# A change to a kernel

A Trainium2 kernel in Tile for eight cores. Each change is traced through the code before it is run; then its result is given, and at the end why.

## The inputs

From the reference program:

~~~python
D_MODEL = 2048
BATCH = 1
SEQ = 1024
DEPTH = 1
CHUNK = 64
HEAD_DIM = 64
N_HEADS = 16
N_KV_HEADS = 2
GROUP = N_HEADS // N_KV_HEADS
ATTN_WIDTH = N_HEADS * HEAD_DIM
KV_WIDTH = N_KV_HEADS * HEAD_DIM
WINDOW = 128
WINDOW_CHUNKS = WINDOW // CHUNK
BAND = WINDOW_CHUNKS * CHUNK
N_BUCKETS = 32
MAX_DISTANCE = 128
CONV_WIDTH = D_MODEL // 2
CONV_K = 3
D_MIX = ATTN_WIDTH + CONV_WIDTH
SPLIT_SIZES = (ATTN_WIDTH, KV_WIDTH, KV_WIDTH, ATTN_WIDTH,
               CONV_WIDTH, CONV_WIDTH, CONV_WIDTH, CONV_WIDTH)
SPLIT_POINTS = tuple(int(s) for s in np.cumsum(SPLIT_SIZES)[:-1])
IN_COLS = int(sum(SPLIT_SIZES))
EPS = 1e-6
NEG = -1e30
kernel_name = "hymba_swa_sink_shortconv_t5bias"
_drawn_inputs = setup_float32
def setup_float32(seed: int = 0) -> dict:
    key = jax.random.key(0)
    ks = jax.random.split(key, 9)
    f32 = jnp.float32
    x = jax.random.normal(ks[0], (BATCH, SEQ, D_MODEL), f32)
    norm_w = 1.0 + 0.02 * jax.random.normal(ks[1], (DEPTH, D_MODEL), f32)
    w_in = jax.random.normal(ks[2], (DEPTH, D_MODEL, IN_COLS), f32) * D_MODEL ** -0.5
    sinks = jax.random.normal(ks[3], (DEPTH, N_HEADS), f32)
    conv_w = jax.random.normal(ks[4], (DEPTH, CONV_K, CONV_WIDTH), f32) * CONV_K ** -0.5
    conv_b = 0.01 * jax.random.normal(ks[5], (DEPTH, CONV_WIDTH), f32)
    w_out = jax.random.normal(ks[6], (DEPTH, D_MIX, D_MODEL), f32) * D_MIX ** -0.5
    rel_bias = 0.5 * jax.random.normal(ks[7], (N_BUCKETS, N_HEADS), f32)
    final_norm_w = 1.0 + 0.02 * jax.random.normal(ks[8], (D_MODEL,), f32)
    return {"x": x, "norm_w": norm_w, "w_in": w_in, "sinks": sinks,
            "conv_w": conv_w, "conv_b": conv_b, "w_out": w_out,
            "rel_bias": rel_bias, "final_norm_w": final_norm_w}
def setup_float32(seed=0):
    import zlib
    import numpy as np
    out = dict(_drawn_inputs(seed))
    spreads = {}
    factors = {'norm_w': 3.449, 'sinks': 64.0, 'conv_b': 61.587, 'final_norm_w': 8.186, 'rel_bias': 5.706}
    for name, (base, spread) in spreads.items():
        noise = np.random.default_rng([zlib.crc32(name.encode()), seed]).standard_normal(out[name].shape)
        drawn = base * np.exp(spread * noise) if base else spread * noise
        out[name] = __import__('jax').numpy.asarray(drawn.astype(out[name].dtype))
    for name, factor in factors.items():
        out[name] = (out[name] * factor).astype(out[name].dtype)
    return out
def setup_inputs():
    return {k: jnp.asarray(v).astype(jnp.bfloat16) for k, v in setup_float32(0).items()}
~~~

## The kernel

This version passes the check below.

~~~python
import math
import numpy as np
import concourse.bass as bass
import concourse.tile as tile
from concourse import mybir
from concourse.masks import make_identity
from concourse.libnrt import PhysicalAddress, get_dma_mask_from_physical, logical_to_physical_core_id
from concourse.kernels.custom_comms.operand import DstId, remote_transfer
BF = mybir.dt.bfloat16
F32 = mybir.dt.float32
ALU = mybir.AluOpType
ACTF = mybir.ActivationFunctionType
AX = mybir.AxisListType
D = 2048
KT = 16
HALO = 64
TOK = 512
EPS = 1e-6
NEG8 = -8e30
def input_shard_spec():
    q = ("core_b", "hbm")
    return {
        "w_out": (None, None, q),
        "sinks": (None, q),
        "conv_w": (None, None, q),
        "conv_b": (None, q),
        "rel_bias": (None, q),
        "final_norm_w": (q,),
    }
def _onehot():
    rel = np.arange(192) - 127
    n = -rel
    half, me = 16, 8
    ret = (n < 0).astype(np.int32) * half
    n = np.abs(n)
    nf = np.maximum(n, 1).astype(np.float32)
    large = me + (np.log(nf / me) / math.log(128 / me) * (half - me)).astype(np.int32)
    large = np.minimum(large, half - 1)
    b = ret + np.where(n < me, n, large).astype(np.int32)
    e = np.zeros((32, 192), np.float32)
    e[b, np.arange(192)] = 8.0
    return e
HALF_GROUP = 4
ENGINES = 16
def _routes(parity):
    phys = [logical_to_physical_core_id(lg, parity, trn_type="TRN2") for lg in range(128)]
    table = {}
    for lg, ps in enumerate(phys):
        chip = lg - lg % 8
        rank = lg % 8
        first = chip + rank - rank % 4
        taken, group = 0, []
        for r in range(first, first + 4):
            pd = phys[r]
            free = get_dma_mask_from_physical(ps, pd) & ~taken
            eng = [e for e in range(ENGINES) if free >> e & 1][:4]
            assert len(eng) == 4
            m = sum(1 << e for e in eng)
            taken |= m
            group.append((pd, m))
        root = phys[chip]
        table[ps] = (rank, group, (root, get_dma_mask_from_physical(ps, root)))
    return table
def kernel(tc, ins, outs):
    nc = tc.nc
    x, w_in = ins["x"], ins["w_in"]
    out = outs[0]
    ET = mybir.EngineType
    routes = [_routes(0), _routes(1)]
    with (
        tc.sbuf_pool(name="sb", bufs=1) as sb,
        tc.sbuf_pool(name="wk", bufs=2) as wk,
        tc.psum_pool(name="ps", bufs=1) as ps,
        tc.tile_pool(name="dr", bufs=1, space=bass.MemoryType.DRAM) as dr,
        tc.manual_schedule(engines={ET.PE, ET.SP, ET.DVE, ET.Activation, ET.Pool}),
    ):
        warm = sb.tile([128, 512], BF, name="warm")
        nc.vector.memset(warm[:], 0.0)
        wps = ps.tile([128, 512], F32, tag="b7", name="wps")
        for _ in range(9):
            nc.tensor.matmul(wps[:], warm[:, 0:128], warm[:], start=True, stop=True)
        params = sb.tile([24, 128], BF, name="params")
        nc.scalar.dma_start(out=params[0:16, :], in_=ins["norm_w"][0].rearrange("(a b) -> a b", a=16))
        nc.scalar.dma_start(out=params[16:22, :], in_=ins["conv_w"][0].rearrange("t (a b) -> (t a) b", a=2))
        nc.scalar.dma_start(out=params[22:24, :], in_=ins["conv_b"][0].rearrange("(a b) -> a b", a=2))
        ident = sb.tile([128, 128], BF, name="ident")
        make_identity(nc, ident[:])
        pid_sp = nc.sync.partition_id()
        half_sp, cq_sp = pid_sp // 4, pid_sp % 4
        pid_g = nc.gpsimd.partition_id()
        cq_g = pid_g % 4
        pid_v = nc.vector.partition_id()
        half_v, cq_v = pid_v // 4, pid_v % 4
        xT = sb.tile([128, KT, HALO + TOK], BF, name="xT")
        Wkv = sb.tile([128, KT, 256], BF, tag="wA", name="Wkv")
        Wq = sb.tile([128, KT, 256], BF, tag="wB", name="Wq")
        Wg = sb.tile([128, KT, 2, 256], BF, tag="wC", name="Wg")
        Wc = sb.tile([128, KT, 3, 256], BF, name="Wc")
        wv = w_in[0].rearrange("(k p) c -> p k c", p=128)
        w5 = w_in[0][:, 1280:6400].rearrange("(k p) (s c) -> p k s c", p=128, s=5)
        csl = bass.ds(cq_sp * 256, 256)
        cslg = bass.ds(cq_g * 256, 256)
        ks = [(0, 1), (1, 2), (2, 4), (4, 8), (8, 12), (12, 16)]
        def load_x(k0, k1):
            nc.sync.dma_start_transpose(
                out=xT[:, k0:k1, HALO:], in_=x[0][bass.ds(half_sp * 512, 512), 128 * k0 : 128 * k1]
            )
        def load_kv(eng, k0, k1):
            eng.dma_start(out=Wkv[:, k0:k1, :], in_=wv[:, k0:k1, 1024:1280])
        load_kv(nc.scalar, 0, 4)
        relb = sb.tile([32, 4], BF, name="relb")
        nc.scalar.dma_start(out=relb[:], in_=ins["rel_bias"][:, :])
        eh = nc.inline_tensor(_onehot(), name="t5_onehot")
        eh_sb = sb.tile([32, 192], F32, name="eh_sb")
        nc.scalar.dma_start(out=eh_sb[:], in_=eh[:, :])
        sink = sb.tile([128, 2], BF, name="sink")
        for gi, (k0, k1) in enumerate(ks):
            if k1 - k0 == 1:
                nc.gpsimd.dma_start(out=Wg[:, k0, :, :], in_=w5[:, k0, 0:5:4, cslg])
            else:
                for s in range(2):
                    nc.gpsimd.dma_start(out=Wg[:, k0:k1, s, :], in_=w5[:, k0:k1, 4 * s, cslg])
            if gi == 1:
                identf = sb.tile([128, 128], F32, name="identf")
                make_identity(nc, identf[:])
        for h in range(2):
            src = ins["sinks"][0].rearrange("(p h) -> h p", h=2)[h : h + 1, :]
            nc.gpsimd.dma_start(out=sink[64 * h : 64 * h + 64, :], in_=src.to_broadcast([64, 2]))
        ones = sb.tile([128, 2], F32, name="ones")
        nc.vector.memset(ones[:], 1.0)
        mhalf = sb.tile([128, 8], F32, name="mhalf")
        nc.vector.memset(mhalf[:], -0.5)
        epsb = sb.tile([128, 1], F32, name="epsb")
        nc.vector.memset(epsb[:], EPS)
        flags = sb.tile([128, 4], F32, name="flags")
        nc.vector.memset(flags[:, 0:1], 0.0)
        nc.vector.memset(flags[:, 1:2], 1.0)
        nc.vector.memset(flags[:, 2:3], NEG8)
        nc.vector.memset(flags[:, 3:4], 0.0)
        keep = sb.tile([128, 1], F32, name="keep")
        nc.vector.tensor_copy(keep[:], flags[:, bass.ds(half_v, 1)])
        negm = sb.tile([128, 1], F32, name="negm")
        nc.vector.tensor_copy(negm[:], flags[:, bass.ds(half_v + 2, 1)])
        pT_ps = ps.tile([128, 24], BF, tag="b7", name="pT_ps")
        nc.tensor.transpose(pT_ps[:], params[:], ident[0:24, 0:24])
        pT = sb.tile([128, 24], F32, name="pT")
        nc.vector.tensor_copy(pT[:], pT_ps[:])
        for gi, (k0, k1) in enumerate(ks):
            load_x(k0, k1)
            nc.sync.dma_start(out=Wq[:, k0:k1, :], in_=wv[:, k0:k1, csl])
            if k0 >= 4:
                load_kv(nc.sync, k0, k1)
            if gi == 4:
                nc.sync.dma_start_transpose(out=xT[:, :, 0:HALO], in_=x[0][bass.ds(half_sp * 448, 64), :])
        relf = sb.tile([32, 4], F32, name="relf")
        t_sb = sb.tile([4, 192], BF, name="t_sb")
        xs0 = sb.tile([128, 2, HALO + TOK], BF, name="xs0")
        xs = [xs0[:, k] if k < 2 else xT[:, k] for k in range(KT)]
        acc = sb.tile([128, HALO + TOK], F32, name="acc")
        wkv = sb.tile([128, KT, 2, 64], BF, name="wkv")
        P1 = [ps.tile([128, TOK], F32, tag=f"b{i}", name=f"p1_{i}") for i in range(7)]
        def lhs1(i, k):
            if i == 0:
                return wkv[:, k, :, :].rearrange("p a b -> p (a b)")
            j = (i - 1) % 2
            if i < 3:
                return Wq[:, k, 128 * j : 128 * j + 128]
            return Wg[:, k, (i - 3) // 2, 128 * j : 128 * j + 128]
        def mm1(i, k):
            nc.tensor.matmul(P1[i][:], lhs1(i, k), xs[k][:, HALO:], start=(k == 0), stop=(k == KT - 1))
        sqs = {}
        def square(k):
            sq = wk.tile([128, TOK], F32, tag="w0", name="sq")
            nc.scalar.activation(sq[:], xT[:, k, HALO:], ACTF.Square)
            sqs[k] = sq
        def scale(k):
            nc.vector.tensor_scalar(xs[k][:, HALO:], xT[:, k, HALO:], pT[:, k : k + 1], None, op0=ALU.mult)
        def accum(k):
            if k == 0:
                nc.vector.tensor_copy(acc[:, HALO:], sqs[k][:])
            else:
                nc.vector.tensor_add(acc[:, HALO:], acc[:, HALO:], sqs[k][:])
        for k0, k1 in [(0, 4)] + ks[3:]:
            nc.vector.tensor_copy(
                wkv[:, k0:k1, :, :],
                Wkv[:, k0:k1, :].rearrange("p k (s h c) -> p k s h c", s=2, h=2)[:, :, :, bass.ds(cq_v // 2, 1), :].rearrange("p k s o c -> p k s (o c)"),
            )
            for k in range(k0, k1):
                square(k)
                scale(k)
                if k >= 1:
                    accum(k - 1)
                if k < 12:
                    for i in (1, 2, 0, 3, 4, 5, 6):
                        mm1(i, k)
                if k == 3:
                    nc.vector.tensor_copy(relf[:], relb[:])
                    t_ps = ps.tile([4, 192], F32, tag="b7", name="t_ps")
                    nc.tensor.matmul(t_ps[:], relf[:], eh_sb[:], start=True, stop=True)
                    nc.vector.tensor_copy(t_sb[:], t_ps[:])
        accum(KT - 1)
        sqh = sb.tile([128, KT, HALO], F32, name="sqh")
        nc.scalar.activation(sqh[:], xT[:, :, 0:HALO], ACTF.Square)
        nc.vector.tensor_tensor(
            xs0[:, :, 0:HALO], xT[:, 0:2, 0:HALO], pT[:, 0:2].unsqueeze(2).to_broadcast([128, 2, HALO]), op=ALU.mult
        )
        nc.vector.tensor_reduce(acc[:, 0:HALO], sqh[:].rearrange("p k t -> p t k"), axis=AX.X, op=ALU.add)
        nc.vector.tensor_tensor(
            xT[:, 2:, 0:HALO], xT[:, 2:, 0:HALO], pT[:, 2:KT].unsqueeze(2).to_broadcast([128, KT - 2, HALO]), op=ALU.mult
        )
        scr = dr.tile([4, 64, 192], BF, name="scr")
        nc.sync.dma_start(out=scr[:], in_=t_sb[:].unsqueeze(1).to_broadcast([4, 64, 192]))
        def load_c(s, k0, k1):
            nc.sync.dma_start(out=Wc[:, k0:k1, s, :], in_=w5[:, k0:k1, 1 + s, csl])
        for k0, k1 in ((0, 8), (8, 16)):
            load_c(0, k0, k1)
        bias = sb.tile([128, 2, 2, 128], BF, name="bias")
        sf = scr[:].rearrange("h i u -> h (i u)")
        for p in range(2):
            for h in range(2):
                src = sf[2 * p + h : 2 * p + h + 1, 63 : 63 + 64 * 191].rearrange("o (i u) -> (o i) u", u=191)[:, 0:128]
                nc.sync.dma_start(out=bias[64 * h : 64 * h + 64, 0, p, :], in_=src)
        for s in (1, 2):
            for k0, k1 in ((0, 8), (8, 16)):
                load_c(s, k0, k1)
        wo = sb.tile([128, KT, 512], BF, name="wo")
        nc.sync.dma_start(out=wo[:], in_=ins["w_out"][0].rearrange("(k p) c -> p k c", p=128))
        xres = sb.tile([128, 4, 512], BF, name="xres")
        nc.sync.dma_start(
            out=xres[:],
            in_=x[0][bass.ds(half_sp * 512, 512), bass.ds(cq_sp * 512, 512)].rearrange("(t p) c -> p t c", p=128),
        )
        fw = sb.tile([128, 512], BF, name="fw")
        nc.sync.dma_start(out=fw[:], in_=ins["final_norm_w"].rearrange("(a b) -> a b", a=1).to_broadcast([128, 512]))
        st = ps.tile([128, 8], F32, tag="b7", name="st")
        blk = [HALO, HALO + 128, HALO + 256, HALO + 384, 0]
        for j, b in enumerate(blk):
            nc.tensor.matmul(st[:, j : j + 1], acc[:, b : b + 128], ones[:, 0:1], start=True, stop=True, skip_group_check=True)
        r = sb.tile([128, 5], F32, name="r")
        nc.vector.tensor_scalar(r[:], st[:, 0:5], 1.0 / D, EPS, op0=ALU.mult, op1=ALU.add)
        nc.gpsimd.tensor_tensor(r[:], r[:], mhalf[:, 0:5], op=ALU.pow)
        bias0 = sb.tile([128, 2, 2, 128], BF, name="bias0")
        nc.vector.tensor_copy(bias[:, 1, :, :], bias[:, 0, :, :])
        nc.vector.tensor_copy(bias0[:], bias[:])
        nc.vector.tensor_scalar(bias0[:, 0, :, 0:64], bias[:, 0, :, 0:64], negm[:], None, op0=ALU.add)
        sinkf = sb.tile([128, 2], F32, name="sinkf")
        nc.vector.tensor_copy(sinkf[:], sink[:])
        for i in (0, 1):
            for k in range(12, KT):
                mm1(i, k)
        RB = sb.tile([128, HALO + TOK], F32, name="RB")
        RBp = ps.tile([128, TOK], F32, tag="b7", name="RBp")
        for j in range(4):
            nc.tensor.matmul(RBp[:, 128 * j : 128 * j + 128], r[:, j : j + 1].to_broadcast([128, 128]), identf[:], start=True, stop=True, skip_group_check=True)
        nc.scalar.copy(RB[:, HALO:], RBp[:])
        for k in range(12, KT):
            mm1(2, k)
        hb = ps.tile([128, 2, HALO], F32, tag="b7", name="hb")
        nc.tensor.matmul(hb[:, 0, :], r[:, 4:5].to_broadcast([128, 128]), identf[:, 0:HALO], start=True, stop=True, skip_group_check=True)
        for k in range(KT):
            nc.tensor.matmul(hb[:, 1, :], lhs1(0, k), xs[k][:, 0:HALO], start=(k == 0), stop=(k == KT - 1), skip_group_check=True)
        nc.scalar.copy(RB[:, 0:HALO], hb[:, 0, :])
        for i in (3, 4, 5, 6):
            for k in range(12, KT):
                mm1(i, k)
        kvT = sb.tile([128, HALO + TOK], BF, name="kvT")
        kT2 = sb.tile([128, HALO + TOK], BF, name="kT2")
        nc.vector.tensor_mul(kvT[:, HALO:], P1[0][:], RB[:, HALO:])
        qT = []
        for p in range(2):
            t = sb.tile([128, TOK], BF, name=f"qT{p}")
            nc.vector.tensor_mul(t[:], P1[1 + p][:], RB[:, HALO:])
            qT.append(t)
        nc.vector.tensor_mul(kvT[:, 0:HALO], hb[:, 1, :], RB[:, 0:HALO])
        nc.scalar.copy(kT2[64:128, :], kvT[0:64, :])
        sg = [sb.tile([128, TOK], BF, name=f"sg{i}") for i in range(4)]
        gss = {}
        def presilu(i):
            gs = wk.tile([128, TOK], F32, tag=f"gs{i % 2}", name="gs")
            nc.vector.tensor_mul(gs[:], P1[3 + i][:], RB[:, HALO:])
            th = sb.tile([128, TOK], F32, name=f"th{i}")
            nc.scalar.activation(th[:], gs[:], ACTF.Tanh, scale=0.5)
            gss[i] = (gs, th)
        def gate(i):
            gs, th = gss[i]
            nc.vector.scalar_tensor_tensor(sg[i][:], th[:], 1.0, gs[:], op0=ALU.add, op1=ALU.mult)
        RB2 = sb.tile([128, HALO + TOK], F32, name="RB2")
        yr = [
            sb.tile([128, 8, 516], BF, tag="wA", name="yr0"),
            sb.tile([128, 8, 516], BF, tag="wB", name="yr1"),
        ]
        yr23 = sb.tile([128, 2, 8, 516], BF, tag="wC", name="yr23")
        nc.gpsimd.memset(yr[0][:], 0.0)
        nc.gpsimd.memset(yr[1][:], 0.0)
        nc.gpsimd.memset(yr23[:], 0.0)
        yv = [yr[0][:], yr[1][:], yr23[:, 0], yr23[:, 1]]
        ysend = sb.tile([128, 4, 516], BF, name="ysend")
        nc.gpsimd.memset(ysend[:, :, 512:516], 0.0)
        v_sb = sb.tile([128, 8, 64], BF, name="v_sb")
        PT = sb.tile([128, 16, 128], BF, name="PT")
        sst = {}
        def scores(s, bank):
            S = ps.tile([128, 2, 2, 128], F32, tag=bank, name="S")
            bt = bias0 if s == 0 else bias
            nc.tensor.matmul(S[:], ident[:], bt[:], start=True, stop=False, skip_group_check=True)
            for c in range(2):
                n = 2 * s + c
                for p in range(2):
                    for h in range(2):
                        r_ = slice(64 * h, 64 * h + 64)
                        kt = kvT if h == 0 else kT2
                        nc.tensor.matmul(
                            S[r_, c, p, :], qT[p][r_, 64 * n : 64 * n + 64], kt[r_, 64 * n : 64 * n + 128],
                            start=False, stop=True, skip_group_check=True,
                        )
            sst[s] = S
        def smax(s):
            S = sst[s]
            mx = wk.tile([128, 2, 2], F32, name="mx")
            nc.vector.tensor_reduce(mx[:], S[:], axis=AX.X, op=ALU.max)
            mm = wk.tile([128, 2, 2], F32, name="mm")
            nc.vector.scalar_tensor_tensor(
                mm[:], mx[:], 0.125, sinkf[:].unsqueeze(1).to_broadcast([128, 2, 2]), op0=ALU.mult, op1=ALU.max
            )
            nm = wk.tile([128, 2, 2], F32, name="nm")
            nc.vector.tensor_scalar(nm[:], mm[:], -1.0, None, op0=ALU.mult)
            sd = wk.tile([128, 2, 2], F32, name="sd")
            nc.vector.tensor_tensor(sd[:], sinkf[:].unsqueeze(1).to_broadcast([128, 2, 2]), mm[:], op=ALU.subtract)
            es = sb.tile([128, 2, 2], F32, name=f"es{s}")
            den = sb.tile([128, 2, 2], F32, name=f"den{s}")
            E = wk.tile([128, 2, 2, 128], F32, tag="w0", name="E")
            for c in range(2):
                for p in range(2):
                    nc.scalar.activation(
                        E[:, c, p, :], S[:, c, p, :], ACTF.Exp, scale=0.125,
                        bias=nm[:, c, p : p + 1], accum_out=den[:, c, p : p + 1],
                    )
            nc.scalar.activation(es[:], sd[:], ACTF.Exp)
            sst[s] = (E, den, es)
        def snorm(s):
            E, den, es = sst[s]
            nc.vector.tensor_add(den[:], den[:], es[:])
            nc.vector.reciprocal(den[:], den[:])
            Pn = wk.tile([128, 2, 2, 128], BF, name="Pn")
            nc.vector.tensor_tensor(Pn[:], E[:], den[:].unsqueeze(3).to_broadcast([128, 2, 2, 128]), op=ALU.mult)
            sst[s] = Pn
        def transp(s, bank):
            pt_ps = ps.tile([128, 4, 128], BF, tag=bank, name="pt_ps")
            for i in range(4):
                nc.tensor.transpose(pt_ps[:, i, :], sst[s][:, i // 2, i % 2, :], ident[:])
            nc.scalar.copy(PT[:, 4 * s : 4 * s + 4, :], pt_ps[:])
        m_at = sb.tile([128, 2, TOK], BF, name="m_at")
        m_cA = sb.tile([128, 2, 256], BF, name="m_cA")
        m_cB = [sb.tile([128, 256], BF, name=f"m_cB{j}") for j in range(2)]
        r_at = sb.tile([128, 4, 2, TOK], BF, name="r_at")
        r_cA = sb.tile([128, 4, 2, 256], BF, name="r_cA")
        r_cB = [sb.tile([128, 4, 256], BF, name=f"r_cB{j}") for j in range(2)]
        def values(p, bank):
            O = ps.tile([128, TOK], F32, tag=bank, name=f"O{p}")
            for n in range(8):
                for h in range(2):
                    nc.tensor.matmul(
                        O[64 * h : 64 * h + 64, 64 * n : 64 * n + 64], v_sb[:, n, :], PT[:, 2 * n + p, 64 * h : 64 * h + 64],
                        start=True, stop=True, skip_group_check=True,
                    )
            nc.vector.scalar_tensor_tensor(m_at[:, p, :], O[:], 0.5, sg[p][:], op0=ALU.mult, op1=ALU.mult)
        u = [sb.tile([128, 2 + TOK], F32, name=f"u{j}") for j in range(2)]
        class Conv:
            def __init__(self, part, j, dst):
                self.part, self.j, self.dst = part, j, dst
                self.t0 = HALO + 256 * part
                self.lo = self.t0 - 2 if part == 0 else self.t0
                self.nt = 258 if part == 0 else 256
            def mm(self, i):
                a, n = (self.t0, 256) if i == 2 else (self.lo, self.nt)
                t = ps.tile([128, 258], F32, tag=f"b{3 + i}", name="cps")
                for k in range(KT):
                    nc.tensor.matmul(t[:, 0:n], Wc[:, k, i, 128 * self.j : 128 * self.j + 128], xs[k][:, a : a + n], start=(k == 0), stop=(k == KT - 1))
                return t
            def h(self):
                hp = self.mm(0)
                self.hs = wk.tile([128, 258], F32, name="hs")
                nc.vector.tensor_mul(self.hs[:, 0 : self.nt], hp[:, 0 : self.nt], RB2[:, self.lo : self.lo + self.nt])
            def zpre(self):
                self.z = wk.tile([128, 256], F32, name="z")
                b0 = 256 * self.part
                nc.vector.tensor_mul(self.z[:], RB[:, self.t0 : self.t0 + 256], sg[2 + self.j][:, b0 : b0 + 256])
            def c(self):
                j, b0 = self.j, 256 * self.part
                cp = self.mm(1)
                o = self.lo - HALO + 2
                nc.vector.tensor_mul(u[j][:, o : o + self.nt], self.hs[:, 0 : self.nt], cp[:, 0 : self.nt])
                if self.part == 0:
                    nc.vector.tensor_scalar(u[j][:, 0:2], u[j][:, 0:2], keep[:], None, op0=ALU.mult)
                cw = lambda t: pT[:, 16 + 2 * t + j : 17 + 2 * t + j]
                y = wk.tile([128, 256], F32, name="y")
                nc.scalar.activation(y[:], u[j][:, b0 : b0 + 256], ACTF.Identity, scale=cw(0), bias=pT[:, 22 + j : 23 + j])
                nc.vector.scalar_tensor_tensor(y[:], u[j][:, b0 + 1 : b0 + 257], cw(1), y[:], op0=ALU.mult, op1=ALU.add)
                nc.vector.scalar_tensor_tensor(y[:], u[j][:, b0 + 2 : b0 + 258], cw(2), y[:], op0=ALU.mult, op1=ALU.add)
                nc.vector.scalar_tensor_tensor(self.z[:], y[:], 0.5, self.z[:], op0=ALU.mult, op1=ALU.mult)
            def b(self):
                bp = self.mm(2)
                nc.vector.tensor_mul(self.dst, bp[:, 0:256], self.z[:])
        def lhs2(kk, T):
            t0 = 128 * T
            if kk < 8:
                return r_at[:, kk // 2, kk % 2, t0 : t0 + 128]
            a, j = (kk - 8) % 4, (kk - 8) // 4
            if T < 2:
                return r_cA[:, a, j, t0 : t0 + 128]
            return r_cB[j][:, a, t0 - 256 : t0 - 128]
        def wrow(kk):
            if kk < 8:
                return kk
            return 8 + 2 * ((kk - 8) % 4) + (kk - 8) // 4
        def proj(T, c0, c1, bank):
            n = c1 - c0
            op = ps.tile([128, 512], F32, tag=bank, name=f"op{T}")
            for kk in range(KT):
                nc.tensor.matmul(op[:, 0:n], lhs2(kk, T), wo[:, wrow(kk), c0:c1], start=(kk == 0), stop=(kk == KT - 1))
            yf = wk.tile([128, 512], F32, tag="gs0", name="yf")
            nc.vector.tensor_add(yf[:, 0:n], op[:, 0:n], xres[:, T, c0:c1])
            junk = wk.tile([128, 512], F32, tag="w2", name="junk")
            ss = wk.tile([128, 1], F32, name="ss")
            nc.scalar.activation(junk[:, 0:n], yf[:, 0:n], ACTF.Square, accum_out=ss[:])
            nc.vector.tensor_mul(ysend[:, T, c0:c1], yf[:, 0:n], fw[:, c0:c1])
            return ss
        def sums(T, ss):
            nc.vector.tensor_copy(ysend[:, T, 512:513], ss[:])
            nc.vector.tensor_tensor(ysend[:, T, 513:514], ss[:], ysend[:, T, 512:513], op=ALU.subtract)
        def final(T, act):
            tot = wk.tile([128, 2], F32, name="tot")
            nc.vector.tensor_reduce(tot[:], yv[T][:, :, 512:514].rearrange("p (h a) o -> p h a o", h=2), axis=AX.XY, op=ALU.add)
            rs = wk.tile([128, 2], F32, name="rs")
            nc.scalar.activation(rs[:], tot[:], ACTF.Sqrt, scale=1.0 / D, bias=epsb[:])
            nc.vector.reciprocal(rs[:], rs[:])
            for h in range(2):
                o = yv[T][:, 4 * h : 4 * h + 4, 0:512]
                if act:
                    nc.scalar.activation(o, o, ACTF.Copy, scale=rs[:, h : h + 1])
                else:
                    nc.vector.tensor_scalar(o, o, rs[:, h : h + 1], None, op0=ALU.mult)
                nc.sync.dma_start(out=out[0][512 * h + 128 * T : 512 * h + 128 * T + 128, :].rearrange("p (a c) -> p a c", a=4), in_=o)
        with tc.collective(
            replica_groups=[list(range(8))],
            shared_outs=[r_at[:], r_cA[:], r_cB[0][:], r_cB[1][:], yr[0][:], yr[1][:], yr23[:]],
            sems=9,
        ) as cc:
            def group_send(pieces):
                for arm in tc.SwitchCoreId([ET.Pool], n=256):
                    rank, group, _ = routes[arm.node_id_4 & 1][arm.pa.phys]
                    for s, src, dst in pieces:
                        transfers = []
                        for pd, m in group:
                            pa = PhysicalAddress.from_phys(pd)
                            transfers.append(remote_transfer(
                                dst_ids=[DstId(rid=pa.rid, pnc=pa.pnc)], dma_engine_mask=m,
                                remote_sem=cc.sems[s].sem, src=src, dst=dst[:, rank % 4],
                            ))
                        cc.remote_dma_fused(transfers)
                for s, src, dst in pieces:
                    cc.wait_inc(cc.sems[s], ENGINES, acquire=[dst])
            def root_send(pieces):
                for arm in tc.SwitchCoreId([ET.Pool], n=256):
                    table = routes[arm.node_id_4 & 1]
                    rank, _, (pd, m) = table[arm.pa.phys]
                    pa = PhysicalAddress.from_phys(pd)
                    for s, src, dst in pieces:
                        cc.remote_dma_fused([remote_transfer(
                            dst_ids=[DstId(rid=pa.rid, pnc=pa.pnc)], dma_engine_mask=m,
                            remote_sem=cc.sems[s].sem, src=src, dst=dst[:, rank],
                        )])
                        if rank == 0:
                            got = sum(bin(v[2][1]).count("1") for v in table.values() if v[2][0] == pd)
                            cc.wait_inc(cc.sems[s], got, acquire=[dst])
            A0, A1 = Conv(0, 0, m_cA[:, 0, :]), Conv(0, 1, m_cA[:, 1, :])
            B0, B1 = Conv(1, 0, m_cB[0][:]), Conv(1, 1, m_cB[1][:])
            presilu(0)
            scores(0, "b7")
            smax(0)
            presilu(1)
            scores(1, "b0")
            smax(1)
            presilu(2)
            nc.vector.tensor_mul(RB2[:], RB[:], RB[:])
            scores(2, "b1")
            snorm(0)
            smax(2)
            presilu(3)
            scores(3, "b2")
            gate(2)
            A0.h()
            snorm(1)
            smax(3)
            A0.zpre()
            A0.c()
            snorm(2)
            gate(3)
            A0.b()
            vt_ps = ps.tile([128, 8, 128], BF, tag="b6", name="vt_ps")
            for n in range(8):
                nc.tensor.transpose(vt_ps[:, n, :], kvT[:, 64 * n : 64 * n + 128], ident[:])
            nc.scalar.copy(v_sb[:], vt_ps[:, :, 64:128])
            transp(0, "b7")
            transp(1, "b0")
            snorm(3)
            A1.h()
            gate(0)
            A1.zpre()
            A1.c()
            gate(1)
            A1.b()
            transp(2, "b1")
            transp(3, "b2")
            values(0, "b6")
            values(1, "b7")
            B0.h()
            B0.zpre()
            B0.c()
            B0.b()
            group_send([(1, m_cA[:], r_cA[:]), (0, m_at[:], r_at[:]), (2, m_cB[0][:], r_cB[0][:])])
            sums(0, proj(0, 0, 512, "b0"))
            root_send([(4, ysend[:, 0], yv[0])])
            B1.h()
            B1.zpre()
            B1.c()
            B1.b()
            group_send([(3, m_cB[1][:], r_cB[1][:])])
            final(0, False)
            sums(1, proj(1, 0, 512, "b1"))
            root_send([(5, ysend[:, 1], yv[1])])
            sums(2, proj(2, 0, 512, "b2"))
            root_send([(6, ysend[:, 2], yv[2])])
            final(1, False)
            sa = proj(3, 0, 256, "b6")
            sb_ = proj(3, 256, 512, "b7")
            nc.vector.tensor_add(sb_[:], sa[:], sb_[:])
            sums(3, sb_)
            root_send([(7, ysend[:, 3, 0:256], yv[3][:, :, 0:256]), (8, ysend[:, 3, 256:516], yv[3][:, :, 256:516])])
            final(2, True)
            final(3, False)
~~~

## The check

Each version is built for the chip and then run in the instruction-level simulator with its race detector on. The run must end, and the outputs must be finite and agree with the reference within bounds. A version can fail by a data race, a semaphore race, a deadlock, NaN or inf, wrong values, a read of memory that it has not written, or a refusal by the build. The simulator fills memory that was never written with NaN and refuses most reads of bytes that still belong to an earlier tile. Tile gives a tile its slot at its first write; tiles of one tag take their slots in the order in which the code first writes them, while other ready work may be reordered; a deadlock over slots is found when the kernel is built. The race detector takes semaphore waits and drains, with what follows from them, as order. Queue order serves between TensorE's matmuls and transposes, except in the row-tile case below; on another engine it does not order a compute instruction's write after an earlier compute instruction's read, whatever the distance. It also counts as data races, when nothing orders them, two engines on one PSUM bank and 32-partition quadrant, reads included; two matmuls from different row tiles of one tiling mode into one bank and quadrant; and two Pool instructions in which different Q7 cores both read or both write the same 16 partitions, the cores being counted from each operand's start partition. A wait on an engine's compute instruction covers its earlier compute instructions. Most reads of SBUF or PSUM bytes last written under another tensor's name are refused, padding included.

## Change 1, to the kernel above

~~~diff
--- before.py
+++ after.py
@@ -114,15 +114,16 @@
         eh_sb = sb.tile([32, 192], F32, name="eh_sb")
         nc.scalar.dma_start(out=eh_sb[:], in_=eh[:, :])
         sink = sb.tile([128, 2], BF, name="sink")
-        for gi, (k0, k1) in enumerate(ks):
+        def load_g(eng, k0, k1, cs):
             if k1 - k0 == 1:
-                nc.gpsimd.dma_start(out=Wg[:, k0, :, :], in_=w5[:, k0, 0:5:4, cslg])
+                eng.dma_start(out=Wg[:, k0, :, :], in_=w5[:, k0, 0:5:4, cs])
             else:
                 for s in range(2):
-                    nc.gpsimd.dma_start(out=Wg[:, k0:k1, s, :], in_=w5[:, k0:k1, 4 * s, cslg])
-            if gi == 1:
-                identf = sb.tile([128, 128], F32, name="identf")
-                make_identity(nc, identf[:])
+                    eng.dma_start(out=Wg[:, k0:k1, s, :], in_=w5[:, k0:k1, 4 * s, cs])
+        for k0, k1 in ks[:3]:
+            load_g(nc.gpsimd, k0, k1, cslg)
+        identf = sb.tile([128, 128], F32, name="identf")
+        make_identity(nc, identf[:])
         for h in range(2):
             src = ins["sinks"][0].rearrange("(p h) -> h p", h=2)[h : h + 1, :]
             nc.gpsimd.dma_start(out=sink[64 * h : 64 * h + 64, :], in_=src.to_broadcast([64, 2]))
@@ -145,13 +146,14 @@
         nc.tensor.transpose(pT_ps[:], params[:], ident[0:24, 0:24])
         pT = sb.tile([128, 24], F32, name="pT")
         nc.vector.tensor_copy(pT[:], pT_ps[:])
-        for gi, (k0, k1) in enumerate(ks):
+        def load_group(k0, k1):
             load_x(k0, k1)
             nc.sync.dma_start(out=Wq[:, k0:k1, :], in_=wv[:, k0:k1, csl])
             if k0 >= 4:
                 load_kv(nc.sync, k0, k1)
-            if gi == 4:
-                nc.sync.dma_start_transpose(out=xT[:, :, 0:HALO], in_=x[0][bass.ds(half_sp * 448, 64), :])
+                load_g(nc.sync, k0, k1, csl)
+        for k0, k1 in ks[:4]:
+            load_group(k0, k1)
         relf = sb.tile([32, 4], F32, name="relf")
         t_sb = sb.tile([4, 192], BF, name="t_sb")
         xs0 = sb.tile([128, 2, HALO + TOK], BF, name="xs0")
@@ -180,7 +182,31 @@
                 nc.vector.tensor_copy(acc[:, HALO:], sqs[k][:])
             else:
                 nc.vector.tensor_add(acc[:, HALO:], acc[:, HALO:], sqs[k][:])
+        def halo():
+            sqh = sb.tile([128, KT, HALO], F32, name="sqh")
+            nc.scalar.activation(sqh[:], xT[:, :, 0:HALO], ACTF.Square)
+            nc.vector.tensor_tensor(
+                xs0[:, :, 0:HALO], xT[:, 0:2, 0:HALO], pT[:, 0:2].unsqueeze(2).to_broadcast([128, 2, HALO]), op=ALU.mult
+            )
+            nc.vector.tensor_tensor(
+                xT[:, 2:, 0:HALO], xT[:, 2:, 0:HALO], pT[:, 2:KT].unsqueeze(2).to_broadcast([128, KT - 2, HALO]), op=ALU.mult
+            )
+            nc.vector.tensor_reduce(acc[:, 0:HALO], sqh[:].rearrange("p k t -> p t k"), axis=AX.X, op=ALU.add)
+        scr = dr.tile([4, 64, 192], BF, name="scr")
+        bias = sb.tile([128, 2, 2, 128], BF, name="bias")
         for k0, k1 in [(0, 4)] + ks[3:]:
+            if k0 == 4:
+                load_group(8, 12)
+                nc.sync.dma_start_transpose(out=xT[:, :, 0:HALO], in_=x[0][bass.ds(half_sp * 448, 64), :])
+                nc.sync.dma_start(out=scr[:], in_=t_sb[:].unsqueeze(1).to_broadcast([4, 64, 192]))
+                load_group(12, 16)
+                sf = scr[:].rearrange("h i u -> h (i u)")
+                for p in range(2):
+                    for h in range(2):
+                        src = sf[2 * p + h : 2 * p + h + 1, 63 : 63 + 64 * 191].rearrange("o (i u) -> (o i) u", u=191)[:, 0:128]
+                        nc.sync.dma_start(out=bias[64 * h : 64 * h + 64, 0, p, :], in_=src)
+            if k0 == 12:
+                halo()
             nc.vector.tensor_copy(
                 wkv[:, k0:k1, :, :],
                 Wkv[:, k0:k1, :].rearrange("p k (s h c) -> p k s h c", s=2, h=2)[:, :, :, bass.ds(cq_v // 2, 1), :].rearrange("p k s o c -> p k s (o c)"),
@@ -199,28 +225,9 @@
                     nc.tensor.matmul(t_ps[:], relf[:], eh_sb[:], start=True, stop=True)
                     nc.vector.tensor_copy(t_sb[:], t_ps[:])
         accum(KT - 1)
-        sqh = sb.tile([128, KT, HALO], F32, name="sqh")
-        nc.scalar.activation(sqh[:], xT[:, :, 0:HALO], ACTF.Square)
-        nc.vector.tensor_tensor(
-            xs0[:, :, 0:HALO], xT[:, 0:2, 0:HALO], pT[:, 0:2].unsqueeze(2).to_broadcast([128, 2, HALO]), op=ALU.mult
-        )
-        nc.vector.tensor_reduce(acc[:, 0:HALO], sqh[:].rearrange("p k t -> p t k"), axis=AX.X, op=ALU.add)
-        nc.vector.tensor_tensor(
-            xT[:, 2:, 0:HALO], xT[:, 2:, 0:HALO], pT[:, 2:KT].unsqueeze(2).to_broadcast([128, KT - 2, HALO]), op=ALU.mult
-        )
-        scr = dr.tile([4, 64, 192], BF, name="scr")
-        nc.sync.dma_start(out=scr[:], in_=t_sb[:].unsqueeze(1).to_broadcast([4, 64, 192]))
         def load_c(s, k0, k1):
             nc.sync.dma_start(out=Wc[:, k0:k1, s, :], in_=w5[:, k0:k1, 1 + s, csl])
-        for k0, k1 in ((0, 8), (8, 16)):
-            load_c(0, k0, k1)
-        bias = sb.tile([128, 2, 2, 128], BF, name="bias")
-        sf = scr[:].rearrange("h i u -> h (i u)")
-        for p in range(2):
-            for h in range(2):
-                src = sf[2 * p + h : 2 * p + h + 1, 63 : 63 + 64 * 191].rearrange("o (i u) -> (o i) u", u=191)[:, 0:128]
-                nc.sync.dma_start(out=bias[64 * h : 64 * h + 64, 0, p, :], in_=src)
-        for s in (1, 2):
+        for s in range(3):
             for k0, k1 in ((0, 8), (8, 16)):
                 load_c(s, k0, k1)
         wo = sb.tile([128, KT, 512], BF, name="wo")
@@ -274,28 +281,23 @@
         nc.vector.tensor_mul(kvT[:, 0:HALO], hb[:, 1, :], RB[:, 0:HALO])
         nc.scalar.copy(kT2[64:128, :], kvT[0:64, :])
         sg = [sb.tile([128, TOK], BF, name=f"sg{i}") for i in range(4)]
-        gss = {}
-        def presilu(i):
+        def silu(i):
             gs = wk.tile([128, TOK], F32, tag=f"gs{i % 2}", name="gs")
             nc.vector.tensor_mul(gs[:], P1[3 + i][:], RB[:, HALO:])
-            th = sb.tile([128, TOK], F32, name=f"th{i}")
-            nc.scalar.activation(th[:], gs[:], ACTF.Tanh, scale=0.5)
-            gss[i] = (gs, th)
-        def gate(i):
-            gs, th = gss[i]
-            nc.vector.scalar_tensor_tensor(sg[i][:], th[:], 1.0, gs[:], op0=ALU.add, op1=ALU.mult)
+            nc.scalar.activation(sg[i][:], gs[:], ACTF.Silu)
         RB2 = sb.tile([128, HALO + TOK], F32, name="RB2")
-        yr = [
-            sb.tile([128, 8, 516], BF, tag="wA", name="yr0"),
-            sb.tile([128, 8, 516], BF, tag="wB", name="yr1"),
+        nc.gpsimd.tensor_mul(RB2[:], RB[:], RB[:])
+        gv = Wg[:].rearrange("p (t r a) s c -> p t r (a s c)", t=2, r=8)
+        yv = [
+            Wkv[:].rearrange("p (r a) c -> p r (a c)", r=8),
+            Wq[:].rearrange("p (r a) c -> p r (a c)", r=8),
+            gv[:, 0],
+            gv[:, 1],
         ]
-        yr23 = sb.tile([128, 2, 8, 516], BF, tag="wC", name="yr23")
-        nc.gpsimd.memset(yr[0][:], 0.0)
-        nc.gpsimd.memset(yr[1][:], 0.0)
-        nc.gpsimd.memset(yr23[:], 0.0)
-        yv = [yr[0][:], yr[1][:], yr23[:, 0], yr23[:, 1]]
-        ysend = sb.tile([128, 4, 516], BF, name="ysend")
-        nc.gpsimd.memset(ysend[:, :, 512:516], 0.0)
+        yss = sb.tile([128, 4, 8, 2], BF, name="yss")
+        nc.gpsimd.memset(yss[:], 0.0)
+        ysend = sb.tile([128, 4, 512], BF, name="ysend")
+        ssend = sb.tile([128, 4, 2], BF, name="ssend")
         v_sb = sb.tile([128, 8, 64], BF, name="v_sb")
         PT = sb.tile([128, 16, 128], BF, name="PT")
         sst = {}
@@ -328,7 +330,7 @@
             nc.vector.tensor_tensor(sd[:], sinkf[:].unsqueeze(1).to_broadcast([128, 2, 2]), mm[:], op=ALU.subtract)
             es = sb.tile([128, 2, 2], F32, name=f"es{s}")
             den = sb.tile([128, 2, 2], F32, name=f"den{s}")
-            E = wk.tile([128, 2, 2, 128], F32, tag="w0", name="E")
+            E = wk.tile([128, 2, 2, 128], F32, tag="w0" if s < 2 else "w2", name="E")
             for c in range(2):
                 for p in range(2):
                     nc.scalar.activation(
@@ -342,28 +344,30 @@
             nc.vector.tensor_add(den[:], den[:], es[:])
             nc.vector.reciprocal(den[:], den[:])
             Pn = wk.tile([128, 2, 2, 128], BF, name="Pn")
-            nc.vector.tensor_tensor(Pn[:], E[:], den[:].unsqueeze(3).to_broadcast([128, 2, 2, 128]), op=ALU.mult)
+            nc.gpsimd.tensor_tensor(Pn[:], E[:], den[:].unsqueeze(3).to_broadcast([128, 2, 2, 128]), op=ALU.mult)
             sst[s] = Pn
         def transp(s, bank):
             pt_ps = ps.tile([128, 4, 128], BF, tag=bank, name="pt_ps")
             for i in range(4):
                 nc.tensor.transpose(pt_ps[:, i, :], sst[s][:, i // 2, i % 2, :], ident[:])
             nc.scalar.copy(PT[:, 4 * s : 4 * s + 4, :], pt_ps[:])
-        m_at = sb.tile([128, 2, TOK], BF, name="m_at")
+        m_at = [sb.tile([128, 2, 256], BF, name=f"m_at{t}") for t in range(2)]
         m_cA = sb.tile([128, 2, 256], BF, name="m_cA")
         m_cB = [sb.tile([128, 256], BF, name=f"m_cB{j}") for j in range(2)]
-        r_at = sb.tile([128, 4, 2, TOK], BF, name="r_at")
+        r_at = [sb.tile([128, 4, 2, 256], BF, name=f"r_at{t}") for t in range(2)]
         r_cA = sb.tile([128, 4, 2, 256], BF, name="r_cA")
         r_cB = [sb.tile([128, 4, 256], BF, name=f"r_cB{j}") for j in range(2)]
-        def values(p, bank):
-            O = ps.tile([128, TOK], F32, tag=bank, name=f"O{p}")
-            for n in range(8):
-                for h in range(2):
-                    nc.tensor.matmul(
-                        O[64 * h : 64 * h + 64, 64 * n : 64 * n + 64], v_sb[:, n, :], PT[:, 2 * n + p, 64 * h : 64 * h + 64],
-                        start=True, stop=True, skip_group_check=True,
-                    )
-            nc.vector.scalar_tensor_tensor(m_at[:, p, :], O[:], 0.5, sg[p][:], op0=ALU.mult, op1=ALU.mult)
+        def values(t, bank):
+            O = ps.tile([128, 2, 256], F32, tag=bank, name=f"O{t}")
+            for n in range(4 * t, 4 * t + 4):
+                for p in range(2):
+                    for h in range(2):
+                        nc.tensor.matmul(
+                            O[64 * h : 64 * h + 64, p, 64 * n - 256 * t : 64 * n - 256 * t + 64], v_sb[:, n, :], PT[:, 2 * n + p, 64 * h : 64 * h + 64],
+                            start=True, stop=True, skip_group_check=True,
+                        )
+            for p in range(2):
+                nc.vector.tensor_mul(m_at[t][:, p, :], O[:, p, :], sg[p][:, 256 * t : 256 * t + 256])
         u = [sb.tile([128, 2 + TOK], F32, name=f"u{j}") for j in range(2)]
         class Conv:
             def __init__(self, part, j, dst):
@@ -382,9 +386,9 @@
                 self.hs = wk.tile([128, 258], F32, name="hs")
                 nc.vector.tensor_mul(self.hs[:, 0 : self.nt], hp[:, 0 : self.nt], RB2[:, self.lo : self.lo + self.nt])
             def zpre(self):
-                self.z = wk.tile([128, 256], F32, name="z")
+                self.z = sb.tile([128, 256], F32, name=f"z{self.part}{self.j}")
                 b0 = 256 * self.part
-                nc.vector.tensor_mul(self.z[:], RB[:, self.t0 : self.t0 + 256], sg[2 + self.j][:, b0 : b0 + 256])
+                nc.gpsimd.tensor_mul(self.z[:], RB[:, self.t0 : self.t0 + 256], sg[2 + self.j][:, b0 : b0 + 256])
             def c(self):
                 j, b0 = self.j, 256 * self.part
                 cp = self.mm(1)
@@ -397,14 +401,14 @@
                 nc.scalar.activation(y[:], u[j][:, b0 : b0 + 256], ACTF.Identity, scale=cw(0), bias=pT[:, 22 + j : 23 + j])
                 nc.vector.scalar_tensor_tensor(y[:], u[j][:, b0 + 1 : b0 + 257], cw(1), y[:], op0=ALU.mult, op1=ALU.add)
                 nc.vector.scalar_tensor_tensor(y[:], u[j][:, b0 + 2 : b0 + 258], cw(2), y[:], op0=ALU.mult, op1=ALU.add)
-                nc.vector.scalar_tensor_tensor(self.z[:], y[:], 0.5, self.z[:], op0=ALU.mult, op1=ALU.mult)
+                nc.vector.tensor_mul(self.z[:], y[:], self.z[:])
             def b(self):
                 bp = self.mm(2)
                 nc.vector.tensor_mul(self.dst, bp[:, 0:256], self.z[:])
         def lhs2(kk, T):
             t0 = 128 * T
             if kk < 8:
-                return r_at[:, kk // 2, kk % 2, t0 : t0 + 128]
+                return r_at[T // 2][:, kk // 2, kk % 2, t0 % 256 : t0 % 256 + 128]
             a, j = (kk - 8) % 4, (kk - 8) // 4
             if T < 2:
                 return r_cA[:, a, j, t0 : t0 + 128]
@@ -426,25 +430,22 @@
             nc.vector.tensor_mul(ysend[:, T, c0:c1], yf[:, 0:n], fw[:, c0:c1])
             return ss
         def sums(T, ss):
-            nc.vector.tensor_copy(ysend[:, T, 512:513], ss[:])
-            nc.vector.tensor_tensor(ysend[:, T, 513:514], ss[:], ysend[:, T, 512:513], op=ALU.subtract)
-        def final(T, act):
+            nc.vector.tensor_copy(ssend[:, T, 0:1], ss[:])
+            nc.vector.tensor_tensor(ssend[:, T, 1:2], ss[:], ssend[:, T, 0:1], op=ALU.subtract)
+        def final(T):
             tot = wk.tile([128, 2], F32, name="tot")
-            nc.vector.tensor_reduce(tot[:], yv[T][:, :, 512:514].rearrange("p (h a) o -> p h a o", h=2), axis=AX.XY, op=ALU.add)
+            nc.vector.tensor_reduce(tot[:], yss[:, T].rearrange("p (h a) o -> p h a o", h=2), axis=AX.XY, op=ALU.add)
             rs = wk.tile([128, 2], F32, name="rs")
             nc.scalar.activation(rs[:], tot[:], ACTF.Sqrt, scale=1.0 / D, bias=epsb[:])
             nc.vector.reciprocal(rs[:], rs[:])
             for h in range(2):
-                o = yv[T][:, 4 * h : 4 * h + 4, 0:512]
-                if act:
-                    nc.scalar.activation(o, o, ACTF.Copy, scale=rs[:, h : h + 1])
-                else:
-                    nc.vector.tensor_scalar(o, o, rs[:, h : h + 1], None, op0=ALU.mult)
+                o = yv[T][:, 4 * h : 4 * h + 4]
+                nc.vector.tensor_scalar(o, o, rs[:, h : h + 1], None, op0=ALU.mult)
                 nc.sync.dma_start(out=out[0][512 * h + 128 * T : 512 * h + 128 * T + 128, :].rearrange("p (a c) -> p a c", a=4), in_=o)
         with tc.collective(
             replica_groups=[list(range(8))],
-            shared_outs=[r_at[:], r_cA[:], r_cB[0][:], r_cB[1][:], yr[0][:], yr[1][:], yr23[:]],
-            sems=9,
+            shared_outs=[r_at[0][:], r_at[1][:], r_cA[:], r_cB[0][:], r_cB[1][:], Wkv[:], Wq[:], Wg[:], yss[:]],
+            sems=10,
         ) as cc:
             def group_send(pieces):
                 for arm in tc.SwitchCoreId([ET.Pool], n=256):
@@ -466,36 +467,39 @@
                     rank, _, (pd, m) = table[arm.pa.phys]
                     pa = PhysicalAddress.from_phys(pd)
                     for s, src, dst in pieces:
-                        cc.remote_dma_fused([remote_transfer(
-                            dst_ids=[DstId(rid=pa.rid, pnc=pa.pnc)], dma_engine_mask=m,
-                            remote_sem=cc.sems[s].sem, src=src, dst=dst[:, rank],
-                        )])
+                        eng = [1 << e for e in range(ENGINES) if m >> e & 1]
+                        n = len(eng) // len(src)
+                        cc.remote_dma_fused([
+                            remote_transfer(
+                                dst_ids=[DstId(rid=pa.rid, pnc=pa.pnc)], dma_engine_mask=sum(eng[n * i : n * i + n]),
+                                remote_sem=cc.sems[s].sem, src=a, dst=b[:, rank],
+                            )
+                            for i, (a, b) in enumerate(zip(src, dst))
+                        ])
                         if rank == 0:
                             got = sum(bin(v[2][1]).count("1") for v in table.values() if v[2][0] == pd)
-                            cc.wait_inc(cc.sems[s], got, acquire=[dst])
+                            cc.wait_inc(cc.sems[s], got, acquire=dst)
             A0, A1 = Conv(0, 0, m_cA[:, 0, :]), Conv(0, 1, m_cA[:, 1, :])
             B0, B1 = Conv(1, 0, m_cB[0][:]), Conv(1, 1, m_cB[1][:])
-            presilu(0)
+            silu(0)
             scores(0, "b7")
             smax(0)
-            presilu(1)
+            silu(1)
             scores(1, "b0")
+            silu(2)
             smax(1)
-            presilu(2)
-            nc.vector.tensor_mul(RB2[:], RB[:], RB[:])
             scores(2, "b1")
+            silu(3)
+            for cv in (A0, A1, B0, B1):
+                cv.zpre()
+            smax(2)
+            scores(3, "b2")
             snorm(0)
-            smax(2)
-            presilu(3)
-            scores(3, "b2")
-            gate(2)
             A0.h()
             snorm(1)
             smax(3)
-            A0.zpre()
             A0.c()
             snorm(2)
-            gate(3)
             A0.b()
             vt_ps = ps.tile([128, 8, 128], BF, tag="b6", name="vt_ps")
             for n in range(8):
@@ -505,37 +509,32 @@
             transp(1, "b0")
             snorm(3)
             A1.h()
-            gate(0)
-            A1.zpre()
+            values(0, "b6")
             A1.c()
-            gate(1)
             A1.b()
             transp(2, "b1")
             transp(3, "b2")
-            values(0, "b6")
+            B0.h()
             values(1, "b7")
-            B0.h()
-            B0.zpre()
             B0.c()
             B0.b()
-            group_send([(1, m_cA[:], r_cA[:]), (0, m_at[:], r_at[:]), (2, m_cB[0][:], r_cB[0][:])])
+            group_send([(0, m_at[0][:], r_at[0][:]), (1, m_cA[:], r_cA[:]), (9, m_at[1][:], r_at[1][:]), (2, m_cB[0][:], r_cB[0][:])])
             sums(0, proj(0, 0, 512, "b0"))
-            root_send([(4, ysend[:, 0], yv[0])])
+            root_send([(4, [ysend[:, 0], ssend[:, 0]], [yv[0], yss[:, 0]])])
             B1.h()
-            B1.zpre()
             B1.c()
             B1.b()
             group_send([(3, m_cB[1][:], r_cB[1][:])])
-            final(0, False)
+            final(0)
             sums(1, proj(1, 0, 512, "b1"))
-            root_send([(5, ysend[:, 1], yv[1])])
+            root_send([(5, [ysend[:, 1], ssend[:, 1]], [yv[1], yss[:, 1]])])
             sums(2, proj(2, 0, 512, "b2"))
-            root_send([(6, ysend[:, 2], yv[2])])
-            final(1, False)
+            root_send([(6, [ysend[:, 2], ssend[:, 2]], [yv[2], yss[:, 2]])])
+            final(1)
             sa = proj(3, 0, 256, "b6")
             sb_ = proj(3, 256, 512, "b7")
             nc.vector.tensor_add(sb_[:], sa[:], sb_[:])
             sums(3, sb_)
-            root_send([(7, ysend[:, 3, 0:256], yv[3][:, :, 0:256]), (8, ysend[:, 3, 256:516], yv[3][:, :, 256:516])])
-            final(2, True)
-            final(3, False)
+            root_send([(7, [ysend[:, 3, 0:256]], [yv[3][:, :, 0:256]]), (8, [ysend[:, 3, 256:512], ssend[:, 3]], [yv[3][:, :, 256:512], yss[:, 3]])])
+            final(2)
+            final(3)
~~~

### Trace

1. The diff, in order.
 - Wg loads: k 0–3 stay on Pool; k 4–15 move to SP through `load_g`. `identf` is built after the third group.
 - SP loads: groups 4 and 5, the halo transpose, the `scr` write and the `bias` reads move into the k loop. Wc slices load together afterwards.
 - Halo arithmetic becomes `halo()`, run at `k0 == 12`.
 - `presilu`/`gate` become one ACT Silu; the `0.5` factors go.
 - RB2, `zpre` and the Pn product move to Pool; z becomes four `sb` tiles.
 - Receive buffers: `yr`, `yr23` go; views of Wkv, Wq, Wg serve. Sums get `ssend` and `yss`.
 - E uses tag w2 for s = 2, 3.
 - m_at, r_at and `values` split by token half; O is [128,2,256].
 - `root_send` splits its engine mask over a list of pieces; sems 9 to 10.
 - The main order changes; `final` is always on DVE.

2. Is every byte of Wg, Wkv and Wq still written? Pool runs `ks[:3]`, k 0, 1, 2–3. `load_group` runs (0,1), (1,2), (2,4), (4,8), then (8,12) and (12,16) at `k0 == 4`; `if k0 >= 4` loads Wkv and Wg there, and ACT loaded Wkv 0–3. All 16 k are covered. `csl` and `cslg` are the same slice on two engines' registers.

3. Could SP's early wait on `t_sb` stall the loop? The queue at that point has delivered k 0–11 and the halo. `t_sb` needs relb and eh_sb (ACT queue) and the PE up to k = 3, whose Wg comes from Pool. None of it needs group (12,16), so no cycle forms. The `t_sb` write is traced at `if k == 3`, in the (0,4) trip, before the DMA that reads it; the `bias` reads follow the write of the tile `scr`, so Tile carries that dependence. All transposes remain on the SP stream.

4. Is the halo order kept? At `k0 == 12` the halo DMA has been issued. ACT squares raw `xT[:, :, 0:HALO]`; DVE then writes xs0's halo and scales `xT[:, 2:, 0:HALO]` in place, a write after ACT's read that Tile tracks across engines. The reduce reads only sqh. Loop trips touch only columns from HALO up. The statistics matmul for `b = 0` reads acc 0–127, and both its halves are written by then.

5. Silu algebra. Before: (tanh(x/2)+1)·x = 2·silu(x), halved in `values` and in `Conv.c`. Now sg is silu(x) and both halvings are gone, so the values match. `Silu` is a listed activation function. gs tags: i = 0, 2 use both gs0 slots and 1, 3 both gs1 slots; yf takes gs0 only after those reads.

6. Pool operands. RB2, RB, sg, z, E, den and Pn are all SBUF; none is in PSUM. All start at partition 0, so core k always touches its own 16 partitions. RB's two parts are copied by ACT before the RB2 product; sg[2] and sg[3] are written by silu(2) and silu(3), both traced before the `zpre` loop.

7. Does Pn with two slots deadlock now that Pool writes it? Pool order: zpre ×4, Pn0, Pn1, Pn2, Pn3, then `group_send`. Pn2 waits for PE's transp(0). PE before that runs A0's three convolutions and the vt_ps transposes. A0.h, c and b take b3, b4, b5 (freed by silu(0) to silu(2)); vt_ps takes b6, freed by silu(3). transp(0) needs Pn0 and b7, freed by smax(0). A0's DVE work uses a z that Pool made earlier. Pn3 likewise waits only for transp(1). The chain ends without a loop.
 E: s = 0, 1 fill w0 and s = 2, 3 fill w2; junk reuses w2 after the Pn products. All are 2 KiB.

8. `values` by hand. t = 0: n 0–3 reads PT index 2n+p, 0–7, filled by transp(0) and transp(1), which precede it. Columns 64n run 0–192 for each p. t = 1: n 4–7 reads PT 8–15 after transp(2) and transp(3); columns 64n−256 again run 0–192. O is 2·256·4 = 2048 bytes, one bank. b6 was vt_ps, freed by the v_sb copy; b7 was transp(0)'s, freed by its ACT copy. Does DVE read p = 0 while PE writes p = 1 in that bank? Both are in one tile, and Tile serializes same-bank accesses of two engines within a tensor. `lhs2`: T = 3 gives t0 = 384, r_at[1], columns 128–255, which is right.

9. Receive views. Wkv: 16 = 8·2, so (a c) = 2·256 = 512 elements per rank. Wg: t = 2, r = 8, hence a = 1 and (s c) = 512. Every core's `final` reads them, though only rank 0 waits. On other ranks yv holds finite weights under its own tile name, and yss is memset to zero: rs = 1/sqrt(1e-6) = 1000, finite. The old program put zeros into those ranks' outputs, so the result cannot be taken from them; the new contents are equally unused.

10. Could a peer write Wkv, Wq or Wg on the root before its matmuls have read them? Formerly the memsets of `yr` were the tiles' last earlier access. Now the last accesses are DVE's wkv copies and PE's `mm1`, all traced before the collective, with the tensors named in `shared_outs`. How the collective's entry turns prior reads into a ready signal is not printed. Its declared outputs are writes to tiles Tile tracks, so a write after those reads should be ordered; this remains the riskiest access.

11. Semaphore counts. Group pieces: four senders with four engines each give 16 = `ENGINES`, on sems 0, 1, 9, 2, 3, all below 10. Root: with a 16-engine mask, n = 16//2 = 8 and the two transfers use 8+8, so `got` still counts every bit. An odd mask would lose a bit and hang, but the mask tables are not printed; the two-piece halving fits any even count. Piece 7 uses one transfer with the full mask; piece 8 writes columns 256–511 and yss, disjoint from piece 7. `acquire=dst` covers both parts, so `final`'s reads of yv and yss follow the wait. Whether fused transfers may differ in shape is not printed.

12. Sums: `ssend` gets the bf16 value, then the residual, and both are written before each send; `yss[:, T]` reduces over a and o to [128,2]. Space: th (8 KiB) goes, z grows by 2 KiB, wC shrinks by 128 bytes; the total falls.

13. Weighing: no step found a fault. The riskiest new access is the peers' write into the root's weight tiles; `shared_outs=[... Wkv[:], Wq[:], Wg[:], yss[:]]`, after all their reads, closes it as far as the printed lines show. The forecast is a pass, with residual doubt over the collective's entry and the split engine masks.

Verdict before the run: it passes the check (chance of passing: 77 in 100).

### Result

The version passed the check.

## Why change 1 passed

A near version read memory that it had not written, or went out of bounds:

~~~text
concourse.bass_interp.WorkerFailure: Worker process crashed during simulation: 2 (exit code 1), 3 (exit code 1), 4 (exit code 1), 5 (exit code 1), 6 (exit code 1), 7 (exit code 1), 8 (exit code 1)
Worker 2 raised RuntimeError: Attempt to read data for sbuf tensor yr0_472 (id: 64) accessed memory that's potentially conflicting with
- Wkv_135 (line 95, id: 10)
(The other workers' errors are in this exception's `raised`, and on stderr.)
~~~

From that version to this one (the hunks that bear on the fault; 4 others are left out):

~~~diff
--- before.py
+++ after.py
@@ -287,15 +287,16 @@
             nc.scalar.activation(sg[i][:], gs[:], ACTF.Silu)
         RB2 = sb.tile([128, HALO + TOK], F32, name="RB2")
-        yr = [
-            sb.tile([128, 8, 516], BF, tag="wA", name="yr0"),
-            sb.tile([128, 8, 516], BF, tag="wB", name="yr1"),
+        nc.gpsimd.tensor_mul(RB2[:], RB[:], RB[:])
+        gv = Wg[:].rearrange("p (t r a) s c -> p t r (a s c)", t=2, r=8)
+        yv = [
+            Wkv[:].rearrange("p (r a) c -> p r (a c)", r=8),
+            Wq[:].rearrange("p (r a) c -> p r (a c)", r=8),
+            gv[:, 0],
+            gv[:, 1],
         ]
-        yr23 = sb.tile([128, 2, 8, 516], BF, tag="wC", name="yr23")
-        nc.gpsimd.tensor_mul(RB2[:], RB[:], RB[:])
-        yv = [yr[0][:], yr[1][:], yr23[:, 0], yr23[:, 1]]
-        ysend = sb.tile([128, 4, 516], BF, name="ysend")
-        nc.gpsimd.memset(ysend[:, :, 512:516], 0.0)
-        for t in yv:
-            nc.gpsimd.memset(t[:, :, 512:516], 0.0)
+        yss = sb.tile([128, 4, 8, 2], BF, name="yss")
+        nc.gpsimd.memset(yss[:], 0.0)
+        ysend = sb.tile([128, 4, 512], BF, name="ysend")
+        ssend = sb.tile([128, 4, 2], BF, name="ssend")
         v_sb = sb.tile([128, 8, 64], BF, name="v_sb")
         PT = sb.tile([128, 16, 128], BF, name="PT")
@@ -430,19 +431,19 @@
             return ss
         def sums(T, ss):
-            nc.vector.tensor_copy(ysend[:, T, 512:513], ss[:])
-            nc.vector.tensor_tensor(ysend[:, T, 513:514], ss[:], ysend[:, T, 512:513], op=ALU.subtract)
+            nc.vector.tensor_copy(ssend[:, T, 0:1], ss[:])
+            nc.vector.tensor_tensor(ssend[:, T, 1:2], ss[:], ssend[:, T, 0:1], op=ALU.subtract)
         def final(T):
             tot = wk.tile([128, 2], F32, name="tot")
-            nc.vector.tensor_reduce(tot[:], yv[T][:, :, 512:514].rearrange("p (h a) o -> p h a o", h=2), axis=AX.XY, op=ALU.add)
+            nc.vector.tensor_reduce(tot[:], yss[:, T].rearrange("p (h a) o -> p h a o", h=2), axis=AX.XY, op=ALU.add)
             rs = wk.tile([128, 2], F32, name="rs")
             nc.scalar.activation(rs[:], tot[:], ACTF.Sqrt, scale=1.0 / D, bias=epsb[:])
             nc.vector.reciprocal(rs[:], rs[:])
             for h in range(2):
-                o = yv[T][:, 4 * h : 4 * h + 4, 0:512]
+                o = yv[T][:, 4 * h : 4 * h + 4]
                 nc.vector.tensor_scalar(o, o, rs[:, h : h + 1], None, op0=ALU.mult)
                 nc.sync.dma_start(out=out[0][512 * h + 128 * T : 512 * h + 128 * T + 128, :].rearrange("p (a c) -> p a c", a=4), in_=o)
         with tc.collective(
             replica_groups=[list(range(8))],
-            shared_outs=[r_at[0][:], r_at[1][:], r_cA[:], r_cB[0][:], r_cB[1][:], yr[0][:], yr[1][:], yr23[:]],
+            shared_outs=[r_at[0][:], r_at[1][:], r_cA[:], r_cB[0][:], r_cB[1][:], Wkv[:], Wq[:], Wg[:], yss[:]],
             sems=10,
         ) as cc:
~~~

The place most likely to break was `final` on the seven cores that receive nothing. `root_send` addresses only `root`, yet every core runs `o = yv[T][:, 4 * h : 4 * h + 4]` and multiplies it in place.

The original kernel protected this by memsetting all of `yr` and `yr23`. The near version kept those tiles in tags `wA`, `wB` and `wC`, but its loop cleared only `t[:, :, 512:516]`. On a non-root core columns 0–511 of `yr0` therefore still held the bytes loaded as `Wkv`, except rank 7's last 28 columns, which lie past the end of `Wkv`. The message says this: a read of `yr0_472` conflicts with `Wkv_135`. Workers 2 to 8 crashed; worker 1, by likelihood the root, is not listed.

Here `yv` is made of views such as `Wkv[:].rearrange("p (r a) c -> p r (a c)", r=8)`. No second tile takes the slot, so a non-root core reads weights it loaded itself, under their own name. The sums moved to `yss`, which `nc.gpsimd.memset(yss[:], 0.0)` writes in full, so `rs` is finite there.

The deciding rule comes from the check's text and the message: most reads of SBUF or PSUM bytes last written under another tensor's name are refused.

On a chip. No chip run of this version is shown, and a pass in the simulator leaves that open.

The trace in hindsight. Step 9 decided it: non-root cores read finite weights under the tile's own name, and `yss` is zeroed.
Step 3 is false in "has delivered k 0–11 and the halo": those DMAs are only issued by then. No order in the step rests on it.
Step 1's "`final` is always on DVE" holds for its scaling; its `Sqrt` stays on ACT.
Step 9 is false in "only rank 0 waits": as called here, `cc.wait_inc` only declares a count and executes nothing. Reads of the buffers in `acquire=` after the join wait on every core, the join padding the arms that declare none.
Steps 10 and 11 rested on unprinted lines: how the collective orders peers' writes after earlier reads, the mask widths, and fused transfers of different shapes. The pass settles these for the simulator only. Step 10 was ranked riskiest; the near failure lay at step 9's reads.

To carry over. When a clearing memset of an SBUF receive buffer is narrowed or removed, check the cores that receive nothing: for most reads, every byte they still read must have been last written there under the tile name used by the read.
